# A change to a kernel

A Trainium2 kernel in Tile. Each change is traced through the code before it is run; then its result is given, and at the end why.

## The inputs

From the reference program:

~~~python
D_MODEL = 1024
BATCH = 1
SEQ = 2048
DEPTH = 1
MIX_WIDTH = D_MODEL
GLA_WIDTH = MIX_WIDTH // 2
GLA_HEADS = 4
GLA_DV = GLA_WIDTH // GLA_HEADS
GLA_DK = GLA_DV // 2
GLA_KEY_WIDTH = GLA_HEADS * GLA_DK
GATE_RANK = 16
GATE_TAU = 16.0
CHUNK = 64
FNET_WIDTH = MIX_WIDTH - GLA_WIDTH
FNET_GROUPS = 4
FNET_GDIM = FNET_WIDTH // FNET_GROUPS
LN_EPS = 1e-5
RMS_EPS = 1e-6
DEEPNORM_ALPHA = (2.0 * DEPTH) ** 0.25
DEEPNORM_BETA = (8.0 * DEPTH) ** -0.25
_SPLITS = [GLA_KEY_WIDTH,
           GLA_KEY_WIDTH,
           GLA_WIDTH,
           GATE_RANK,
           GATE_RANK,
           GLA_WIDTH,
           FNET_WIDTH,
           FNET_WIDTH]
IN_WIDTH = sum(_SPLITS)
_OFFSETS = list(np.cumsum(_SPLITS)[:-1])
kernel_name = "hybrid_gla_fnet_deepnorm_encoder"
_drawn_inputs = setup_inputs
def setup_inputs(seed: int = 0) -> dict:
    key = jax.random.key(seed)
    ks = jax.random.split(key, 12)
    x = jax.random.normal(ks[0], (BATCH, SEQ, D_MODEL), jnp.float32)
    w_in = jax.random.normal(ks[1], (DEPTH, D_MODEL, IN_WIDTH), jnp.float32) * D_MODEL ** -0.5
    v0, v1 = 2 * GLA_KEY_WIDTH, 2 * GLA_KEY_WIDTH + GLA_WIDTH
    w_in = w_in.at[:, :, v0:v1].multiply(DEEPNORM_BETA)
    w_gate_up_fwd = jax.random.normal(ks[2], (DEPTH, GATE_RANK, GLA_KEY_WIDTH), jnp.float32) * GATE_RANK ** -0.5
    b_gate_fwd = jax.random.normal(ks[3], (DEPTH, GLA_KEY_WIDTH), jnp.float32) * 0.1
    w_gate_up_bwd = jax.random.normal(ks[4], (DEPTH, GATE_RANK, GLA_KEY_WIDTH), jnp.float32) * GATE_RANK ** -0.5
    b_gate_bwd = jax.random.normal(ks[5], (DEPTH, GLA_KEY_WIDTH), jnp.float32) * 0.1
    gla_norm_g = 1.0 + 0.02 * jax.random.normal(ks[6], (DEPTH, GLA_WIDTH), jnp.float32)
    w_fnet = jax.random.normal(ks[7], (DEPTH, FNET_GROUPS, FNET_GDIM, FNET_GDIM), jnp.float32) * FNET_GDIM ** -0.5
    w_out = jax.random.normal(ks[8], (DEPTH, MIX_WIDTH, D_MODEL), jnp.float32) * (MIX_WIDTH ** -0.5 * DEEPNORM_BETA)
    ln_g = 1.0 + 0.02 * jax.random.normal(ks[9], (DEPTH, D_MODEL), jnp.float32)
    ln_b = 0.02 * jax.random.normal(ks[10], (DEPTH, D_MODEL), jnp.float32)
    return {"x": x, "w_in": w_in, "w_gate_up_fwd": w_gate_up_fwd, "b_gate_fwd": b_gate_fwd,
            "w_gate_up_bwd": w_gate_up_bwd, "b_gate_bwd": b_gate_bwd, "gla_norm_g": gla_norm_g,
            "w_fnet": w_fnet, "w_out": w_out, "ln_g": ln_g, "ln_b": ln_b}
def setup_inputs(seed=0):
    import zlib
    import numpy as np
    out = dict(_drawn_inputs(seed))
    spreads = {}
    factors = {'w_gate_up_fwd': 4.062,
     'b_gate_fwd': 8.0,
     'w_gate_up_bwd': 3.977,
     'b_gate_bwd': 8.0,
     'gla_norm_g': 8.0,
     'ln_g': 2.85,
     'ln_b': 2.921}
    for name, (base, spread) in spreads.items():
        noise = np.random.default_rng([zlib.crc32(name.encode()), seed]).standard_normal(out[name].shape)
        drawn = base * np.exp(spread * noise) if base else spread * noise
        out[name] = __import__('jax').numpy.asarray(drawn.astype(out[name].dtype))
    for name, factor in factors.items():
        out[name] = (out[name] * factor).astype(out[name].dtype)
    return out
~~~

## The kernel

This version passes the check below. Parts that the changes do not touch are left out, as marked.

~~~python
import math
from contextlib import ExitStack
import numpy as np
import concourse.bass as bass
import concourse.tile as tile
from concourse import mybir
F32 = mybir.dt.float32
F32R = mybir.dt.float32r
BF16 = mybir.dt.bfloat16
U8 = mybir.dt.uint8
I32 = mybir.dt.int32
AF = mybir.ActivationFunctionType
# ... lines 13 to 15 left out
P = 128
SEQ = 2048
DM = 1024
KB = DM // P
BLK = 256
NBLK = SEQ // BLK
NCH = SEQ // P
H = 4
TAU = 16.0
ALPHA = 2.0 ** 0.25
# ... lines 26 to 33 stand in the diff
    def __init__(self, tc, ctx, a):
        self.tc, self.nc, self.ctx, self.a = tc, tc.nc, ctx, a
    def pool(self, name, bufs=1, space=None, ctx=None):
        kw = {} if space is None else {"space": space}
        return (ctx or self.ctx).enter_context(self.tc.tile_pool(name=name, bufs=bufs, **kw))
    def split(self, hi, lo, src, lo_eng=None, hi_eng=None):
        nc = self.nc
        if hi_eng is None:
            nc.scalar.copy(out=hi, in_=src)
        else:
            hi_eng.tensor_copy(out=hi, in_=src)
        (lo_eng or nc.vector).tensor_tensor(out=lo, in0=src, in1=f32(hi), op=ALU.subtract)
    def load_w(self, tag, src, nkb, cols, eng=None):
        nc = self.nc
        w = self.wpool.tile([P, 2, nkb, cols], F32R, name=tag + "_w", tag=tag)
        for k in range(nkb):
            for c in range(0, cols, 512):
                cs = slice(c, c + 512)
                raw = self.xpool.tile([P, 512], F32, name="wraw", tag="wraw", bufs=4)
# ... lines 53 to 74 stand in the diff
        for hf in range(2):
            raw = self.xpool.tile([P, 4, BLK], F32, name="xraw", tag="xraw", bufs=2)
            nc.sync.dma_start(out=raw, in_=self.a["xt"][b, :, 4 * hf:4 * hf + 4, :])
            t = self.xpool.tile([P, 2, 4, BLK], F32R, name="xhl", tag="xhl", bufs=4)
            self.split(t[:, 0], t[:, 1], raw, lo_eng)
            halves.append(t)
        return halves
    def proj_t(self, ps, xh, w, c0):
        for k in range(KB):
            x = xh[k // 4]
            for i, (s, m) in enumerate(((0, 0), (0, 1), (1, 0))):
                self.nc.tensor.matmul(ps, w[:, s, k, c0:c0 + P], x[:, m, k % 4, :],
                                      start=(k == 0 and i == 0), stop=(k == KB - 1 and i == 2))
    def proj_n(self, ps, xh, w, t, c0, cols, ks=range(KB)):
        for k in ks:
            x = xh[k // 4]
            for i, (s, m) in enumerate(((0, 0), (0, 1), (1, 0))):
                self.nc.tensor.matmul(ps, x[:, s, k % 4, t * P:(t + 1) * P], w[:, m, k, c0:c0 + cols],
                                      start=(k == 0 and i == 0), stop=(k == KB - 1 and i == 2))
    def ps(self, tag, shape, bufs):
        return self.psum.tile(shape, F32, name=tag, tag=tag, bufs=bufs)
    def mm(self, shape):
        return self.ps("mm", shape, 4)
    def pa(self, shape):
        return self.ps("pa", shape, 2)
    def pg(self, shape):
        return self.ps("pg", shape, 2)
    def run(self):
        nc, a = self.nc, self.a
        self.const = self.pool("const")
# ... lines 105 to 111 stand in the diff
        self.q_d = [d.tile([P, 4, BLK], F32, name=f"q_d{b}") for b in range(NBLK)]
        self.oi_d = [d.tile([P, 2, 512], F32, name=f"oi_d{b}") for b in range(NBLK)]
        with ExitStack() as ctx:
            self.open_main(ctx)
            with ExitStack() as fctx:
                self.fpool = self.pool("pf", ctx=fctx)
                self.phase1()
                self.phase2()
            self.phase3()
            self.phase4()
        self.general()
    def open_main(self, ctx):
        self.mctx = ctx
        self.wpool = self.pool("wts", ctx=ctx)
# ... lines 126 to 214 stand in the diff
                nc.gpsimd.tensor_tensor(out=eo[:, 8:16], in0=u[:, 0:8], in1=u[:, 8:16], op=ALU.subtract)
                yield
                bb = u
                r = math.sqrt(0.5)
# ... lines 219 to 224 left out
                ADD, SUB = ALU.add, ALU.subtract
# ... lines 226 to 263 left out
                stt(BI(7), W2, c1, UA, SUB)
                stt(BI(3), W3, c1, UB)
# ... lines 266 to 272 stand in the diff
                        src = b4[:, :, 0:8:7, :]
# ... lines 274 to 279 stand in the diff
                m = len(ks)
                yp = self.pa([P, 2, 256])
                for i, k1 in enumerate(ks):
# ... lines 283 to 290 left out
                    seq = [(sl, off, s, mv) for sl, off in parts for s, mv in ((0, 0), (0, 1), (1, 0))]
# ... lines 292 to 296 left out
            def mixdown(g, ks, yhl, yv):
                gs = slice(g * P, (g + 1) * P)
                n = len(ks)
                if ks[0] == 0:
# ... lines 301 to 307 stand in the diff
                pq = []
# ... lines 309 to 315 stand in the diff
                nc.scalar.copy(out=qs[:, 0:n], in_=pq[0][:, 0:n])
                k0 = ks[0]
                nc.vector.tensor_tensor(out=yv[:, k0:k0 + n, :], in0=pq[1][:, 0:n], in1=qs[:, 0:n], op=ALU.add)
                nc.vector.tensor_tensor(out=yv[:, 16 - k0:16 - k0 - n:-1, ::-1], in0=pq[1][:, 0:n],
                                        in1=qs[:, 0:n], op=ALU.subtract)
            def gate_f(g, yf):
                for b in range(NBLK):
                    zf = fp.tile([P, BLK], F32, name="zfl", tag="zfl", bufs=3)
                    nc.sync.dma_start(out=zf, in_=self.zf_d[b][:, g, :])
                    yb = yf[:, b * BLK:(b + 1) * BLK]
                    nc.gpsimd.tensor_tensor(out=yb, in0=yb, in1=zf, op=ALU.mult)
                    if b % 2:
# ... lines 328 to 337 stand in the diff
                    nb = []
                    nf = fft(g + 1, nb) if g < 3 else iter(())
                    yf = fp.tile([P, SEQ], F32, name="yf", tag="yf", bufs=2)
                    yv = yf.rearrange("p (k r) -> p r k", r=16)
                    for ks in ((1, 2), (3, 4), (5, 6), (7,), (0, 8)):
                        yhl = stage2(g, bt, ks)
# ... lines 344 to 354 left out
                    bt = nb
                pend()
                yield
            def zg_all():
                for b in range(NBLK):
                    yield from zg_block(b)
            ga, gb = zg_all(), fnet_pe()
            def wvg_load():
# ... lines 363 to 373 stand in the diff
                    yield
                    if k >= 3:
                        raw, hi, lo = raws[k - 3]
                        with self.tc.issue_after(self.last_silu.ins):
# ... lines 378 to 380 left out
            la, lb, step = True, True, 0
            while la or lb:
                if step >= 18:
# ... lines 384 to 390 stand in the diff
            for _ in gw:
                pass
    def phase3(self):
        nc, a = self.nc, self.a
        V = nc.vector
        S = self.wpool.tile([P, NCH, 512], F32, name="S", tag="wC")
        self.S = S
# ... lines 398 to 402 left out
        alpha = self.const.tile([P, NCH, 4], F32, name="alpha")
        self.cend, self.cst, self.alpha = cend, cst, alpha
        ident, mf, mb, wg = self.ident, self.mf, self.mb, self.wg
        with self.tc.issue_after(self.last_silu.ins):
# ... lines 407 to 422 stand in the diff
                V.tensor_copy(out=rn[:, t, 64:96], in_=rn[:, t, 0:32])
                V.tensor_tensor(out=rn[:, t, 32:64].bitcast(F32R), in0=sl, in1=rn[:, t, 0:32], op=ALU.subtract)
            state = {}
            def pw_part(xh, t, blk):
# ... lines 427 to 436 left out
            def gates(b, blk):
# ... lines 438 to 441 left out
                for t in range(2):
                    nc.tensor.transpose(tp[0:96, t], rn[:, t], ident)
                nc.scalar.copy(out=R[0:96], in_=tp[0:96].rearrange("p t j -> p (t j)"))
# ... lines 445 to 451 stand in the diff
                    gi = g[:, 2 * i:2 * i + 2]
                    nc.scalar.activation(out=gi, in_=z, func=AF.Abs)
                    with self.tc.issue_after(self.preload.ins):
                        nc.scalar.activation(out=gi, in_=gi, func=AF.Exp, scale=-1.0)
# ... lines 456 to 461 left out
                V.tensor_tensor_scan(out=c2[0:64], data0=r2[0:64], data1=g2[0:64], initial=0.0,
                                     op0=ALU.mult, op1=ALU.add)
                V.tensor_tensor_scan(out=c2[64:128, ::-1], data0=r2[64:128, ::-1], data1=g2[64:128, ::-1], initial=0.0,
                                     op0=ALU.mult, op1=ALU.add)
# ... lines 466 to 471 stand in the diff
                V.tensor_copy(out=cmid[:, cs_], in_=cv[:, :, :, MID])
                V.tensor_copy(out=cend[0:64, cs_], in_=gv[0:64, :, :, P - 1])
# ... lines 474 to 477 left out
                nc.scalar.activation(out=eq, in_=g, func=AF.Exp, scale=1.0 / TAU)
                nc.scalar.activation(out=g, in_=g, func=AF.Exp, scale=-1.0 / TAU)
                blk["eq"], blk["ek"] = eq, g
            def scaled(o, e, ps):
# ... lines 482 to 494 stand in the diff
                ts_ = slice(t * P, (t + 1) * P)
                af = self.pa([P, 4, P])
# ... lines 497 to 503 stand in the diff
                    nc.tensor.transpose(kt[:, h], k[:, h, ts_], ident)
                at = gp.tile([P, 4, P], F32, name="at", tag="at", bufs=2)
                V.tensor_tensor(out=at, in0=af, in1=mf.rearrange("p (o i) -> p o i", o=1).broadcast_to([P, 4, P]), op=ALU.mult)
                V.copy_predicated(at.rearrange("p h i -> p (h i)"), mb, ab.rearrange("p h i -> p (h i)"))
                ks = gp.tile([P, 4, P], F32, name="ks", tag="ks", bufs=2)
                nc.scalar.copy(out=ks, in_=kt)
                blk["at"], blk["ks"] = at, ks
            def gla_b(b, t, blk):
                n = 2 * b + t
                at, ks, v = blk["at"], blk["ks"], blk["v"][t]
# ... lines 514 to 526 left out
            def alphas(b):
                n0, n1 = 2 * b, 2 * b + 1
                lo = max(n0 - 1, 0)
# ... lines 530 to 536 left out
            for b in range(NBLK):
                xh = self.load_x(b)
                rn = gp.tile([P, 2, 96], F32, name="rn", tag="rn", bufs=2)
                blk = {"v": [], "rn": rn}
                pw_part(xh, 0, blk)
                if prev:
# ... lines 543 to 548 stand in the diff
                alphas(b)
# ... lines 550 to 556 stand in the diff
                    self.chain_f(2 * b - 2, 2 * b)
                if b > 0:
# ... lines 559 to 566 stand in the diff
                if 0 < b < NBLK - 1:
                    pv_part(xh, 1, blk)
                prev = blk
            b = NBLK
            self.p4_start(prev)
# ... lines 572 to 578 stand in the diff
        V, nc = self.nc.vector, self.nc
        fl = gp.tile([P, NCH * 4], F32, name="fl")
        V.scalar_tensor_tensor(out=fl, in0=self.cend.rearrange("p n h -> p (n h)"), scalar=-1.0,
                               in1=self.cst.rearrange("p n h -> p (n h)"), op0=ALU.mult, op1=ALU.max)
        fm = gp.tile([P, 2], F32, name="fm")
        V.tensor_reduce(out=fm[:, 0:1], in_=fl, axis=mybir.AxisListType.X, op=ALU.max)
        V.tensor_scalar(out=fm[:, 1:2], in0=fm[:, 0:1], scalar1=LIMIT * TAU, scalar2=None, op0=ALU.is_gt)
        fs = self.pg([1, 1])
        one = gp.tile([P, 1], F32, name="fone")
# ... lines 588 to 590 left out
        V.tensor_copy(out=self.flag, in_=fs)
# ... lines 592 to 598 left out
        self.head = {n: self.p4_head(n) for n in (NCH - 1, NCH - 2)}
# ... lines 600 to 603 left out
        mf = d["mf"] = self.xpool.tile([P, 4, BLK], F32, name="mf4", tag="xraw", bufs=2)
# ... lines 605 to 610 left out
    def general(self):
        reg = self.nc.values_load(self.flag[0:1, 0:1], min_val=0, max_val=P)
        with self.tc.If(reg > 0):
            with ExitStack() as ctx:
                gp = self.pool("gen", ctx=ctx)
                for h in range(H):
                    self.general_head(gp, h)
            with ExitStack() as ctx:
                self.open_main(ctx)
# ... lines 620 to 625 stand in the diff
        nc, a = self.nc, self.a
        V = nc.vector
        wq = gp.tile([P, KB, 2, 64], F32, name="gwq", tag="gwq")
        wk = gp.tile([P, KB, 2, 64], F32, name="gwk", tag="gwk")
        wv = gp.tile([P, KB, P], F32, name="gwv", tag="gwv")
        wl = gp.tile([P, KB, 32], F32, name="gwl", tag="gwl")
        wz = gp.tile([33, P], F32, name="gwz", tag="gwz")
# ... lines 633 to 639 left out
        one = gp.tile([P, 1], F32, name="gone", tag="gone")
# ... lines 641 to 669 left out
            s = gp.tile([P, SEQ], F32, name="gs", tag="gs")
# ... lines 671 to 688 left out
    def chain_step(self, dst, src, n, dr):
        ds = slice(64 * dr, 64 * dr + 64)
        S = self.S
        E = self.nc.gpsimd
        E.tensor_tensor(out=S[ds, dst], in0=S[ds, dst], in1=S[ds, src], op=ALU.add)
        d3 = S[ds, dst].rearrange("p (h v) -> p h v", h=4)
        al = self.alpha[ds, n].rearrange("p (h o) -> p h o", o=1).broadcast_to([64, 4, P])
        E.tensor_tensor(out=d3, in0=d3, in1=al, op=ALU.mult)
    def chain_f(self, n0, n1):
        for n in range(max(n0 - 1, 0), min(n1 - 1, NCH - 1)):
            if n + 1 < NCH:
                self.chain_step(n + 1, n, n, 0)
    def p4_head(self, n):
        t = n % 2
# ... lines 703 to 718 stand in the diff
        V = nc.vector
        with ExitStack() as ctx:
            p4 = self.pool("p4", ctx=ctx)
            lng = p4.tile([P, DM], F32, name="lng")
# ... lines 723 to 731 left out
            def prep(n):
# ... lines 733 to 742 left out
                xr = p4.tile([P, DM], F32, name="xr", tag="xr", bufs=2)
# ... lines 744 to 761 left out
            def norm(c):
                ms = self.pg([P, 512])
                nc.tensor.matmul(ms, ones, c["shl"][:, 0], start=True, stop=False)
                nc.tensor.matmul(ms, ones, c["shl"][:, 1], start=False, stop=True)
                rs, o, zg, mix = c["sq"], c["o"], c["zg"], c["mix"]
                nc.scalar.activation(out=rs, in_=ms, func=AF.Ln, bias=e1[:, 0:1], scale=1.0)
                nc.scalar.activation(out=rs, in_=rs, func=AF.Exp, scale=-0.5)
                V.tensor_tensor(out=o, in0=o, in1=rs, op=ALU.mult)
                o3 = o.rearrange("p (h j) -> p h j", h=4)
                zgm[c["n"]] = nc.gpsimd.tensor_tensor(out=zg, in0=o3, in1=zg, op=ALU.mult)
                self.split(mix[:, 0, 0:4], mix[:, 1, 0:4], zg)
# ... lines 773 to 785 stand in the diff
                if n == 0:
                    for hf in range(2):
                        hs = slice(hf * 512, hf * 512 + 512)
                        V.scalar_tensor_tensor(out=r[:, hs], in0=r[:, hs], scalar=mv[:, 0:1], in1=lng[:, hs],
                                               op0=ALU.subtract, op1=ALU.mult)
                        V.scalar_tensor_tensor(out=r[:, hs], in0=r[:, hs], scalar=mv[:, 2:3], in1=lnb[:, hs],
                                               op0=ALU.mult, op1=ALU.add)
                        nc.sync.dma_start(out=a["out"][n * P:(n + 1) * P, hs], in_=r[:, hs])
                    return
                nc.scalar.activation(out=r, in_=r, func=AF.Identity, bias=mv[:, 3:4], scale=mv[:, 2:3])
# ... lines 796 to 814 stand in the diff
    f = lambda n: np.asarray(inp[n])
    x = f("x")[0]
# ... lines 817 to 827 left out
    wg = np.zeros((97, 4, 2, 64), np.float32)
# ... lines 829 to 859 left out
~~~

## The check

Each version is built for the chip and then run in the instruction-level simulator with its race detector on. The run must end, and the outputs must be finite and agree with the reference within bounds. A version can fail by a data race, a semaphore race, a deadlock, NaN or inf, wrong values, a read of memory that it has not written, or a refusal by the build. The simulator fills memory that was never written with NaN and refuses most reads of bytes that still belong to an earlier tile. Tile gives a tile its slot at its first write; tiles of one tag take their slots in the order in which the code first writes them, while other ready work may be reordered; a deadlock over slots is found when the kernel is built.

## Change 1, to the kernel above

~~~diff
--- before.py
+++ after.py
@@ -26,8 +26,11 @@
 LN_EPS = 1e-5
 RMS_EPS64 = 64e-6
 MID = 63
+WARM = 0
 LIMIT = 28.0
-CAP = math.exp(LIMIT + 1.0)
+NS = 6
+AT = (9, 5, 3, 1)
+CAP = (LIMIT + 1.0) * TAU
 def f32(ap):
     return ap.bitcast(F32)
 class Kern:
@@ -53,22 +56,6 @@
                 nc.sync.dma_start(out=raw, in_=src[:, k, cs])
                 self.split(w[:, 0, k, cs], w[:, 1, k, cs], raw, eng, eng)
         return w
-    def load_first(self):
-        nc, a = self.nc, self.a
-        w = self.wpool.tile([P, 2, KB, 512], F32R, name="wA_w", tag="wA")
-        halves = []
-        for hf in range(2):
-            xr = self.xpool.tile([P, 4, BLK], F32, name="xraw", tag="xraw", bufs=2)
-            t = self.xpool.tile([P, 2, 4, BLK], F32R, name="xhl", tag="xhl", bufs=4)
-            halves.append(t)
-            for k in range(4):
-                kb = 4 * hf + k
-                nc.sync.dma_start(out=xr[:, k], in_=a["xt"][0, :, kb, :])
-                wr = self.xpool.tile([P, 512], F32, name="wraw", tag="wraw", bufs=4)
-                nc.sync.dma_start(out=wr, in_=a["w_u"][:, kb, :])
-                self.split(t[:, 0, k], t[:, 1, k], xr[:, k])
-                self.split(w[:, 0, kb], w[:, 1, kb], wr)
-        return halves, w
     def load_x(self, b, lo_eng=None):
         nc = self.nc
         halves = []
@@ -105,7 +92,7 @@
         self.dram = self.pool("scr", space=DRAM)
         self.psum = self.pool("psum", space=PSUM)
         d = self.dram
-        self.u_d = [d.tile([P, 512], F32, name=f"u_d{n}") for n in range(NCH)]
+        self.u_d = [d.tile([P, 2, 512], F32, name=f"u_d{b}") for b in range(NBLK)]
         self.zf_d = [d.tile([P, 4, BLK], F32, name=f"zf_d{b}") for b in range(NBLK)]
         self.zg_d = [d.tile([P, 4, BLK], F32, name=f"zg_d{b}") for b in range(NBLK)]
         self.mf_d = d.tile([P, 4, SEQ], F32, name="mf_d")
@@ -126,89 +113,258 @@
         self.xpool = self.pool("xs", ctx=ctx)
     def phase1(self):
         nc, a = self.nc, self.a
+        V, G = nc.vector, nc.gpsimd
+        ADD, SUB = ALU.add, ALU.subtract
         with ExitStack() as ctx:
             st = self.pool("p1", ctx=ctx)
-            x0, wu = self.load_first()
+            wt = {}
+            raw_w = self.wpool.tile([P, 2, 4, 4, BLK], F32, name="raww", tag="wA")
+            big = [self.wpool.tile([P, 4, 2, 4, BLK], F32R, name=t + "_s", tag=t) for t in ("wC", "wB")]
+            for t, cs in zip(big, (((0, 1), (0, 2), (0, 6), (0, 5)), ((1, 6), (1, 5), (0, 3), (1, 3)))):
+                for j, c in enumerate(cs):
+                    wt[c] = [t[:, j, i] for i in range(2)]
+            for j, c in enumerate((1, 2)):
+                wt[1, c] = [self.fpool.tile([P, 4, BLK], F32R, name="w4", tag=f"h{2 * j + i}") for i in range(2)]
+            W = lambda u, c, i: wt[u, c][i]
+            RW = lambda u, q: raw_w[:, u, q]
+            src = (a["w_u"], a["w_zf"])
+            def w_load(u, q):
+                nc.sync.dma_start(out=RW(u, q), in_=src[u][:, q // 2 * 4:q // 2 * 4 + 4, q % 2 * BLK:(q % 2 + 1) * BLK])
+            def w_split(u, c, raw, eng=None):
+                self.split(W(u, c, 0), W(u, c, 1), raw, eng)
+            ts = {}
+            def w_sums(u):
+                E, eng = (G, G) if u else (V, None)
+                t = ts[u] = [[(st if u else self.fpool).tile([P, 2, BLK], F32, name="ws", tag=f"t{n}") for n in (2, 3)],
+                             [self.xpool.tile([P, 2, BLK], F32, name="ws", tag="wraw", bufs=4) for _ in range(2)]]
+                r = lambda q, h: RW(u, q)[:, 2 * h:2 * h + 2]
+                def sub(o, x, y):
+                    E.tensor_tensor(out=o, in0=x, in1=y, op=SUB)
+                for h in range(2):
+                    sub(t[h][0], r(1, h), r(0, h))
+                    sub(t[h][1], r(3, h), t[h][0])
+                yield
+                w_half(u, 6, 1, eng)
+                yield
+                w_half(u, 5, 0, eng)
+                for h in range(2):
+                    sub(t[h][0], r(3, h), r(1, h))
+                    sub(t[h][1], t[h][1], r(2, h))
+                w_split(u, 3, RW(u, 3), eng)
+                yield
+                yield
+                w_half(u, 7, 0, eng)
+                yield
+                w_half(u, 4, 1, eng)
+                yield
+            def w_half(u, c, o, eng):
+                for h in range(2):
+                    ks = slice(2 * h, 2 * h + 2)
+                    self.split(W(u, c, 0)[:, ks], W(u, c, 1)[:, ks], ts[u][h][o], eng)
+            cnt = [0, 0]
+            def slot(dt=F32R):
+                i = cnt[0] % NS
+                cnt[0] += 1
+                return (self.xpool if i < 4 else st).tile([P, 2, 4, BLK], dt, name="x", tag="xhl" if i < 4 else "xh2",
+                                                          bufs=4 if i < 4 else NS - 4)
+            def quad_x(p, q):
+                return a["xt"][2 * p + q // 2][:, q % 2 * 4:q % 2 * 4 + 4]
+            def x_raw(p, q, load=True):
+                i = cnt[1] % 4
+                cnt[1] += 1
+                t = (self.xpool if i < 2 else st).tile([P, 4, BLK], F32, name="xraw", tag="xraw", bufs=2)
+                if load:
+                    nc.sync.dma_start(out=t, in_=quad_x(p, q))
+                return t
+            def x_split(x, c, raw):
+                if c not in x:
+                    x[c] = slot()
+                self.split(x[c][:, 0], x[c][:, 1], raw)
+            def x_sum(o, i, j, op=SUB):
+                V.tensor_tensor(out=o, in0=i, in1=j, op=op)
+            def x_rest(x, a11, a12, a21, a22):
+                x_sum(a21, a21, a22, ADD)
+                x_sum(a11, a21, a11)
+                x_split(x, 6, a11)
+                x_split(x, 5, a21)
+                x_sum(a21, a22, a11)
+                x_sum(a12, a12, a11)
+                yield
+                x_split(x, 3, a12)
+                yield
+                x_split(x, 7, a21)
+                yield
+                x_split(x, 4, a22)
+                yield
+            def x_prep(p, x):
+                a11 = x_raw(p, 0)
+                x_split(x, 1, a11)
+                yield
+                a12 = x_raw(p, 1)
+                x_split(x, 2, a12)
+                yield
+                yield from x_rest(x, a11, a12, x_raw(p, 2), x_raw(p, 3))
+            def first(x, xn):
+                x[1] = slot()
+                a11 = x_raw(0, 0, False)
+                for k in range(4):
+                    nc.sync.dma_start(out=RW(0, 0)[:, k], in_=a["w_u"][:, k, 0:BLK])
+                    nc.sync.dma_start(out=a11[:, k], in_=a["xt"][0, :, k])
+                    self.split(W(0, 1, 0)[:, k], W(0, 1, 1)[:, k], RW(0, 0)[:, k])
+                    self.split(x[1][:, 0, k], x[1][:, 1, k], a11[:, k], None, V if k == 0 else None)
+                w_load(1, 0)
+                w_split(1, 1, RW(1, 0))
+                a12 = x_raw(0, 1)
+                for u in range(2):
+                    w_load(u, 2)
+                yield 0, 1
+                x_split(x, 2, a12)
+                for u in range(2):
+                    w_split(u, 2, RW(u, 2))
+                an = x["n"] = slot(F32)
+                nc.sync.dma_start(out=an[:, 0], in_=quad_x(1, 0))
+                a21 = x_raw(0, 2)
+                a22 = x_raw(0, 3)
+                for u in range(2):
+                    w_load(u, 1)
+                    w_load(u, 3)
+                    if u == 0:
+                        nc.sync.dma_start(out=an[:, 1], in_=quad_x(1, 1))
+                yield 0, 2
+                x_split(xn, 1, an[:, 0])
+                yield 1, 1
+                x_split(xn, 2, an[:, 1])
+                ws = [w_sums(u) for u in range(2)]
+                for w in ws:
+                    next(w)
+                yield 1, 2
+                xr = x_rest(x, a11, a12, a21, a22)
+                for i in ORDER:
+                    if i != 5:
+                        next(xr)
+                    if i == 7:
+                        t = self.wpool.tile([P, 4, 2, 4, BLK], F32R, name="wA_s", tag="wA")
+                        for j, c in enumerate(((0, 7), (1, 7), (0, 4), (1, 4))):
+                            wt[c] = [t[:, j, i] for i in range(2)]
+                    for w in ws:
+                        next(w)
+                    yield 0, i
+            def second(x):
+                yield from x_rest(x, *[x_raw(1, q) for q in range(4)])
+            ORDER = (6, 5, 3, 7, 4)
+            def product(u, c, x):
+                ps = self.mm([P, 2, BLK])
+                w, xc = wt[u, c], [x[c][:, i] for i in range(2)]
+                s_, m_ = (xc, w) if u == 0 else (w, xc)
+                for i in range(2):
+                    for k in range(4):
+                        for j, (s, m) in enumerate(((0, 0), (0, 1), (1, 0))):
+                            nc.tensor.matmul(ps[:, i], s_[s][:, k, i * P:(i + 1) * P], m_[m][:, k],
+                                             start=(k == 0 and j == 0), stop=(k == 3 and j == 2))
+                return ps
+            acc = {}
+            def tmp(p, u, n):
+                if p == 1 and n == 0:
+                    acc[p, u, n] = xs[0]["n"][:, 0, 2 * u:2 * u + 2]
+                else:
+                    acc[p, u, n] = (st if u else self.fpool).tile([P, 2, BLK], F32, name=f"t{u}{n}", tag=f"t{n}")
+            def store(u, n, p, i, j):
+                t = acc.pop((p, u, n))
+                if u:
+                    nc.scalar.activation(out=t, in_=t, func=AF.Silu)
+                    nc.sync.dma_start(out=self.zf_d[2 * p + i][:, 2 * j:2 * j + 2], in_=t)
+                else:
+                    nc.sync.dma_start(out=self.u_d[2 * p + i][:, :, j * BLK:(j + 1) * BLK], in_=t)
+            def run(u, c, p, x):
+                ps = product(u, c, x)
+                T = lambda n: acc[p, u, n]
+                if c == 1:
+                    tmp(p, u, 0)
+                    nc.scalar.copy(out=T(0), in_=ps)
+                elif c == 2:
+                    tmp(p, u, 1)
+                    V.tensor_tensor(out=T(1), in0=ps, in1=T(0), op=ADD)
+                    store(u, 1, p, 0, 0)
+                elif c in (6, 7):
+                    V.tensor_tensor(out=T(0), in0=ps, in1=T(0), op=ADD)
+                    if c == 7:
+                        G.tensor_tensor(out=T(2), in0=T(2), in1=T(0), op=ADD)
+                        store(u, 2, p, 1, 1)
+                elif c == 5:
+                    tmp(p, u, 2)
+                    tmp(p, u, 3)
+                    nc.scalar.copy(out=T(2), in_=ps)
+                    G.tensor_tensor(out=T(3), in0=T(2), in1=T(0), op=ADD)
+                elif c == 3:
+                    V.tensor_tensor(out=T(3), in0=ps, in1=T(3), op=ADD)
+                    store(u, 3, p, 0, 1)
+                else:
+                    V.tensor_tensor(out=T(0), in0=T(0), in1=ps, op=SUB)
+                    store(u, 0, p, 1, 0)
+            NP = NBLK // 2
+            xs = [{} for _ in range(NP)]
+            both = lambda p, cs: [(u, c, p) for c in cs for u in range(2)]
+            for p, c in first(xs[0], xs[1]):
+                for u in range(2):
+                    run(u, c, p, xs[p])
             self.gn = self.const.tile([P, 4], F32, name="gn")
             nc.sync.dma_start(out=self.gn, in_=a["gn"])
-            wz = self.load_w("wB", a["w_zf"], KB, 512)
-            for b in range(NBLK):
-                xh = x0 if b == 0 else self.load_x(b)
-                pu = [self.mm([P, 512]) for _ in range(2)]
-                if b == 0:
-                    for k in range(KB):
-                        for t in range(2):
-                            self.proj_n(pu[t], xh, wu, t, 0, 512, (k,))
-                for t in range(2):
-                    ps = pu[t]
-                    if b > 0:
-                        self.proj_n(ps, xh, wu, t, 0, 512)
-                    us = st.tile([P, 512], F32, name="us", tag="us", bufs=3)
-                    nc.vector.tensor_copy(out=us, in_=ps)
-                    nc.sync.dma_start(out=self.u_d[2 * b + t], in_=us)
-                zs = st.tile([P, 4, BLK], F32, name="zs", tag="zs", bufs=2)
-                for c in range(4):
-                    ps = self.mm([P, BLK])
-                    self.proj_t(ps, xh, wz, c * P)
-                    nc.scalar.activation(out=zs[:, c], in_=ps, func=AF.Silu)
-                nc.sync.dma_start(out=self.zf_d[b], in_=zs)
-                if b == 3:
-                    self.wzg = self.load_w("wC", a["w_zg"], KB, 512)
-                if b == 5:
-                    ident = self.ident = self.const.tile([P, P], F32, name="ident")
-                    nc.sync.dma_start(out=ident, in_=a["ident"])
-                    mf = self.mf = self.const.tile([P, P], F32, name="mf")
-                    nc.sync.dma_start(out=mf, in_=a["maskf"])
-                    mb = self.mb = self.const.tile([P, 512], U8, name="mb")
-                    nc.vector.tensor_scalar(out=mb.rearrange("p (h i) -> p h i", h=4),
-                                            in0=mf.rearrange("p (o i) -> p o i", o=1).broadcast_to([P, 4, P]),
-                                            scalar1=0.0, scalar2=None, op0=ALU.is_equal)
-                    wgr = self.xpool.tile([97, 512], F32, name="wgr", tag="wraw", bufs=4)
-                    wg = self.wg = self.const.tile([98, 512], F32R, name="wg")
-                    wgl = self.xpool.tile([97, 512], F32R, name="wgl", tag="wraw", bufs=4)
-                    nc.sync.dma_start(out=wgr, in_=a["wg"])
-                    nc.scalar.copy(out=wg[0:97], in_=wgr)
-                    nc.vector.tensor_tensor(out=wgl, in0=wgr, in1=f32(wg[0:97]), op=ALU.subtract)
-                    nc.vector.tensor_copy(out=wg[64:96], in_=f32(wgl[64:96]))
-                    wlo_d = self.dram.tile([1, 512], F32, name="wlo_d")
-                    nc.sync.dma_start(out=wlo_d, in_=f32(wgl[96:97]))
-                    nc.sync.dma_start(out=f32(wg[97:98]), in_=wlo_d)
-                if b == 4:
-                    cs = self.xpool.tile([P, 2, P], F32, name="cs", tag="wraw", bufs=4)
-                    nc.sync.dma_start(out=cs, in_=a["cs"])
-                    wf = self.xpool.tile([P, 512], F32, name="wf", tag="wraw", bufs=4)
-                    nc.sync.dma_start(out=wf, in_=a["wf"])
-                    wcs = self.wcs = self.fpool.tile([P, 2, 2, 512], F32R, name="wcs")
-                    for i in range(2):
-                        ps = self.pa([P, 512])
-                        nc.tensor.matmul(ps, cs[:, i], wf, start=True, stop=True)
-                        self.split(wcs[:, i, 0], wcs[:, i, 1], ps)
+            nxt = second(xs[1])
+            for p in range(1, NP):
+                for _ in nxt:
+                    pass
+                nxt = x_prep(p + 1, xs[p + 1]) if p + 1 < NP else iter(())
+                order = ((1, 2) if p > 1 else ()) + ORDER
+                seq = both(p, order)
+                if p == NP - 1:
+                    seq = seq[:4] + [(0, 6, p), (0, 5, p), (1, 6, p), (1, 5, p)] + seq[8:]
+                for n, (u, c, _) in enumerate(seq):
+                    run(u, c, p, xs[p])
+                    if len(seq) - n in AT:
+                        next(nxt, None)
+                    if p == NP - 1 and (u, c) == (1, 6):
+                        self.wzg = self.load_w("wC", a["w_zg"], KB, 512)
+                if p == 1:
+                    self.consts()
+    def consts(self):
+        nc, a = self.nc, self.a
+        ident = self.ident = self.const.tile([P, P], F32, name="ident")
+        nc.sync.dma_start(out=ident, in_=a["ident"])
+        mf = self.mf = self.const.tile([P, P], F32, name="mf")
+        nc.sync.dma_start(out=mf, in_=a["maskf"])
+        mb = self.mb = self.const.tile([P, 512], U8, name="mb")
+        nc.vector.tensor_scalar(out=mb.rearrange("p (h i) -> p h i", h=4),
+                                in0=mf.rearrange("p (o i) -> p o i", o=1).broadcast_to([P, 4, P]),
+                                scalar1=0.0, scalar2=None, op0=ALU.is_equal)
+        wgr = self.xpool.tile([97, 512], F32, name="wgr", tag="wraw", bufs=4)
+        wg = self.wg = self.const.tile([98, 512], F32R, name="wg")
+        wgl = self.xpool.tile([97, 512], F32R, name="wgl", tag="wraw", bufs=4)
+        nc.sync.dma_start(out=wgr, in_=a["wg"])
+        nc.scalar.copy(out=wg[0:97], in_=wgr)
+        nc.vector.tensor_tensor(out=wgl, in0=wgr, in1=f32(wg[0:97]), op=ALU.subtract)
+        nc.vector.tensor_copy(out=wg[64:96], in_=f32(wgl[64:96]))
+        wlo_d = self.dram.tile([1, 512], F32, name="wlo_d")
+        nc.sync.dma_start(out=wlo_d, in_=f32(wgl[96:97]))
+        nc.sync.dma_start(out=f32(wg[97:98]), in_=wlo_d)
     def phase2(self):
         nc, a = self.nc, self.a
         with ExitStack() as ctx:
             fp = self.pool("p2", ctx=ctx)
-            et = self.wpool.tile([P, 2, 9, 384], F32R, name="et", tag="wB")
-            for k in range(9):
-                raw = self.xpool.tile([P, 384], F32, name="eraw", tag="wraw", bufs=4)
-                nc.sync.dma_start(out=raw, in_=a["etab"][:, k])
-                self.split(et[:, 0, k], et[:, 1, k], raw)
-            wcs = self.wcs
-            def zg_block(b):
-                xh = self.load_x(b, nc.gpsimd)
-                for c in range(4):
-                    zs = fp.tile([P, BLK], F32, name="zs2", tag="zs2", bufs=4)
-                    ps = self.mm([P, BLK])
-                    self.proj_t(ps, xh, self.wzg, c * P)
-                    self.last_silu = nc.scalar.activation(out=zs, in_=ps, func=AF.Silu)
-                    nc.scalar.activation(out=zs, in_=zs, func=AF.Copy, scale=self.gn[:, c:c + 1])
-                    nc.sync.dma_start(out=self.zg_d[b][:, c], in_=zs)
-                    yield
+            cw = self.xpool.tile([P, 768], F32, name="cw", tag="xraw", bufs=2)
+            cs, wf = cw[:, 0:256].rearrange("p (i c) -> p i c", i=2), cw[:, 256:768]
+            nc.sync.dma_start(out=cs, in_=a["cs"])
+            nc.sync.dma_start(out=wf, in_=a["wf"])
+            wcs = [[self.fpool.tile([P, 512], F32R, name="wcs", tag=f"t{2 * i + j}") for j in range(2)] for i in range(2)]
+            for i in range(2):
+                ps = self.pa([P, 512])
+                nc.tensor.matmul(ps, cs[:, i], wf, start=True, stop=True)
+                self.split(wcs[i][0], wcs[i][1], ps)
             fw = self.wpool.tile([P, 56, P], F32, name="fw", tag="wA")
             def fft(g, out):
                 V = nc.vector
                 u = fw[:, 16 * (g % 2):16 * (g % 2) + 16]
-                for n in range(NCH):
-                    nc.sync.dma_start(out=u[:, n], in_=self.u_d[n][:, g * P:(g + 1) * P])
+                for b in range(NBLK):
+                    nc.sync.dma_start(out=u[:, 2 * b:2 * b + 2], in_=self.u_d[b][:, :, g * P:(g + 1) * P])
                 eo = fw[:, 32:48]
                 tm = fw[:, 48:56]
                 V.tensor_tensor(out=eo[:, 0:8], in0=u[:, 0:8], in1=u[:, 8:16], op=ALU.add)
@@ -266,7 +422,7 @@
                 stt(BI(5), W3, c1, UB, SUB)
                 b4 = bb.rearrange("p (i k) c -> p i k c", k=8)
                 for i, (lo, st) in enumerate(((1, 1), (3, 1), (5, 1), (0, 7))):
-                    t = fp.tile([P, 2, 4, P], F32R, name="bhl", tag="bhl", bufs=4)
+                    t = self.fpool.tile([P, 2, 4, P], F32R, name="bhl", tag=f"h{i}")
                     if i < 3:
                         src = b4[:, :, lo:lo + 2, :]
                     else:
@@ -274,6 +430,24 @@
                     self.split(t[:, 0].rearrange("p (i k) c -> p i k c", k=2),
                                t[:, 1].rearrange("p (i k) c -> p i k c", k=2), src)
                     out.append(t)
+                    yield
+            bt0 = []
+            for _ in fft(0, bt0):
+                pass
+            et = self.wpool.tile([P, 2, 9, 384], F32R, name="et", tag="wB")
+            for k in range(9):
+                raw = self.xpool.tile([P, 384], F32, name="eraw", tag="wraw", bufs=4)
+                nc.sync.dma_start(out=raw, in_=a["etab"][:, k])
+                self.split(et[:, 0, k], et[:, 1, k], raw)
+            def zg_block(b):
+                xh = self.load_x(b, nc.gpsimd)
+                for c in range(4):
+                    zs = fp.tile([P, BLK], F32, name="zs2", tag="zs2", bufs=4)
+                    ps = self.mm([P, BLK])
+                    self.proj_t(ps, xh, self.wzg, c * P)
+                    self.last_silu = nc.scalar.activation(out=zs, in_=ps, func=AF.Silu)
+                    nc.scalar.activation(out=zs, in_=zs, func=AF.Copy, scale=self.gn[:, c:c + 1])
+                    nc.sync.dma_start(out=self.zg_d[b][:, c], in_=zs)
                     yield
             def stage2(g, bt, ks):
                 yhl = fp.tile([P, 2, 2, 256], F32R, name="yhl", tag="yhl", bufs=2)
@@ -301,7 +475,7 @@
                     pp = self.pg([P, 2, P])
                     seq = [(i, s, mv) for i in range(2) for s, mv in ((0, 0), (0, 1), (1, 0))]
                     for j, (i, s, mv) in enumerate(seq):
-                        nc.tensor.matmul(pp, wcs[:, i, s, gs], yhl[:, mv, 0:2, i * P:(i + 1) * P],
+                        nc.tensor.matmul(pp, wcs[i][s][:, gs], yhl[:, mv, 0:2, i * P:(i + 1) * P],
                                          start=(j == 0), stop=(j == 5))
                     nc.scalar.copy(out=yv[:, 0:9:8, :], in_=pp)
                     return
@@ -309,7 +483,7 @@
                 for i in (1, 0):
                     pp = self.pg([P, 2, P])
                     for j, (s, mv) in enumerate(((0, 0), (0, 1), (1, 0))):
-                        nc.tensor.matmul(pp[:, 0:n], wcs[:, i, s, gs], yhl[:, mv, 0:n, i * P:(i + 1) * P],
+                        nc.tensor.matmul(pp[:, 0:n], wcs[i][s][:, gs], yhl[:, mv, 0:n, i * P:(i + 1) * P],
                                          start=(j == 0), stop=(j == 2))
                     pq.append(pp)
                 qs = fp.tile([P, 2, P], F32, name="qs", tag="qs")
@@ -328,10 +502,8 @@
                         bs = slice((b - 1) * BLK, (b + 1) * BLK)
                         nc.sync.dma_start(out=self.mf_d[:, g, bs], in_=yf[:, bs])
             def fnet_pe():
-                bt = []
-                for _ in fft(0, bt):
-                    pass
-                for _ in range(5):
+                bt = bt0
+                for _ in range(WARM):
                     yield
                 pend = None
                 for g in range(4):
@@ -363,11 +535,11 @@
                 w = self.wvg = self.wpool.tile([P, 2, KB, 544], F32R, name="wA_w", tag="wA")
                 raws = []
                 for k in range(KB + 4):
-                    if k < KB:
+                    if 0 < k <= KB:
                         raw = self.xpool.tile([P, 512], F32, name="wraw", tag="wraw", bufs=4)
-                        nc.sync.dma_start(out=raw, in_=a["w_vg"][:, k, 0:512])
-                        raws.append((raw, w[:, 0, k, 0:512], w[:, 1, k, 0:512]))
-                    elif k == KB:
+                        nc.sync.dma_start(out=raw, in_=a["w_vg"][:, k - 1, 0:512])
+                        raws.append((raw, w[:, 0, k - 1, 0:512], w[:, 1, k - 1, 0:512]))
+                    elif k == 0:
                         raw = self.xpool.tile([P, KB, 32], F32, name="wraw", tag="wraw", bufs=4)
                         nc.sync.dma_start(out=raw, in_=a["w_vg"][:, :, 512:544])
                         raws.append((raw, w[:, 0, :, 512:544], w[:, 1, :, 512:544]))
@@ -384,7 +556,7 @@
                     next(gw, 0)
                 if la:
                     la = next(ga, 0) is None
-                for _ in range(2 if step > 5 else 1):
+                for _ in range(2 if step > WARM else 1):
                     if lb:
                         lb = next(gb, 0) is None
                 step += 1
@@ -407,16 +579,15 @@
             self.preload = nc.scalar.preload_act_table_set("natural_log_exp_and_others")
         self.px = self.pool("px", ctx=self.mctx)
         wvg = self.wvg
-        wqk = self.load_w("wB", a["w_qk"], KB, 512)
         with ExitStack() as ctx:
             gp = self.pool("p3", ctx=ctx)
             rst = gp.tile([P, 2, 512], BF16, name="rst")
-            nc.vector.memset(rst, 1.0)
+            nc.gpsimd.memset(rst, 1.0)
             rv = rst.rearrange("p t (s j) -> p (t s) j", j=P)
-            nc.vector.memset(rv[0:64, :, 0:1], 0.0)
-            nc.vector.memset(rv[64:128, :, P - 1:P], 0.0)
+            nc.gpsimd.memset(rv[0:64, :, 0:1], 0.0)
+            nc.gpsimd.memset(rv[64:128, :, P - 1:P], 0.0)
             one = gp.tile([P, 1], F32, name="one")
-            nc.vector.memset(one, 1.0)
+            nc.gpsimd.memset(one, 1.0)
             def gate_evac(pg_, t, rn):
                 sl = pg_[:, 240:272]
                 nc.scalar.copy(out=rn[:, t, 0:32].bitcast(F32R), in_=sl)
@@ -445,7 +616,7 @@
                 g = gp.tile([P, 4, BLK], F32, name="g", tag="g", bufs=2)
                 zs = []
                 for i in range(2):
-                    z = self.pg([P, 2, BLK])
+                    z = self.mm([P, 2, BLK])
                     for h in range(2):
                         hh = 2 * i + h
                         nc.tensor.matmul(z[:, h], wg[:, hh * P:(hh + 1) * P], R, start=True, stop=True)
@@ -466,6 +637,7 @@
                 c8 = c.rearrange("p h (t j) -> p (h t) j", j=P)
                 g8 = g.rearrange("p h (t j) -> p (h t) j", j=P)
                 V.tensor_tensor(out=g8, in0=c8, in1=c8[:, :, MID:MID + 1].broadcast_to([P, 8, P]), op=ALU.subtract)
+                V.tensor_scalar(out=g8, in0=g8, scalar1=-CAP, scalar2=CAP, op0=ALU.max, op1=ALU.min)
                 cv = c.rearrange("p h (t j) -> p t h j", j=P)
                 gv = g.rearrange("p h (t j) -> p t h j", j=P)
                 cs_ = slice(2 * b, 2 * b + 2)
@@ -482,13 +654,12 @@
                 for par in range(2):
                     for dr in range(2):
                         ds = slice(64 * dr, 64 * dr + 64)
-                        V.scalar_tensor_tensor(out=o[ds, par::2], in0=e[ds, par::2], scalar=CAP,
-                                               in1=ps[64 * par:64 * par + 64], op0=ALU.min, op1=ALU.mult)
+                        V.tensor_tensor(out=o[ds, par::2], in0=e[ds, par::2], in1=ps[64 * par:64 * par + 64], op=ALU.mult)
                 return o
-            def qk(xh, c0):
+            def qk(xh, c0, w):
                 ps = self.mm([P, 2, BLK])
                 for i in range(2):
-                    self.proj_t(ps[:, i], xh, wqk, c0 + i * P)
+                    self.proj_t(ps[:, i], xh, w, c0 + i * P)
                 return ps
             def gla_a(b, t, blk):
                 q, k = blk["q"], blk["k"]
@@ -497,7 +668,6 @@
                 ab = self.pa([P, 4, P])
                 for h in range(4):
                     nc.tensor.matmul(af[:, h], k[0:64, h, ts_], q[0:64, h, ts_], start=True, stop=True)
-                for h in range(4):
                     nc.tensor.matmul(ab[:, h], k[64:128, h, ts_], q[64:128, h, ts_], start=True, stop=True)
                 kt = self.pg([P, 4, P])
                 for h in range(4):
@@ -543,6 +713,8 @@
                     gla_a(b - 1, 0, prev)
                 pw_part(xh, 1, blk)
                 if b == 0:
+                    wqk = self.load_w("wB", a["w_qk"], KB, 512)
+                if b == 0:
                     pv_part(xh, 0, blk)
                     pv_part(xh, 1, blk)
                 gates(b, blk)
@@ -550,7 +722,10 @@
                 if prev:
                     gla_b(b - 1, 0, prev)
                     gla_a(b - 1, 1, prev)
-                qps = qk(xh, 0)
+                if b == NBLK - 1:
+                    kps = qk(xh, 256, wqk)
+                    blk["k"] = scaled(gp.tile([P, 4, BLK], F32, name="kp", tag="kp"), blk["ek"], kps)
+                qps = qk(xh, 0, wqk)
                 blk["q"] = scaled(self.px.tile([P, 4, BLK], F32, name="qp", tag="qp", bufs=2), blk["eq"], qps)
                 if prev:
                     gla_b(b - 1, 1, prev)
@@ -559,8 +734,9 @@
                     pv_part(xh, 0, blk)
                 if b == NBLK - 1:
                     pv_part(xh, 1, blk)
-                kps = qk(xh, 256)
-                blk["k"] = scaled(gp.tile([P, 4, BLK], F32, name="kp", tag="kp"), blk["ek"], kps)
+                if b < NBLK - 1:
+                    kps = qk(xh, 256, wqk)
+                    blk["k"] = scaled(gp.tile([P, 4, BLK], F32, name="kp", tag="kp"), blk["ek"], kps)
                 blk["oi"] = self.px.tile([P, 2, 512], F32, name="oi", tag="oi", bufs=2)
                 if b < NBLK - 1:
                     nc.sync.dma_start(out=self.q_d[b], in_=blk["q"])
@@ -572,7 +748,6 @@
             for t in range(2):
                 gla_a(b - 1, t, prev)
                 gla_b(b - 1, t, prev)
-                self.outp(self.head[NCH - 1 - t], [4, 5, 6, 7])
             self.chain_f(2 * b - 2, 2 * b)
             self.find_range(gp)
     def find_range(self, gp):
@@ -620,6 +795,8 @@
                 self.px = self.pool("px0", ctx=ctx)
                 self.S = self.wpool.tile([P, NCH, 512], F32, name="S0", tag="wC")
                 self.nc.vector.memset(self.S, 0.0)
+                for b in range(NBLK):
+                    self.nc.sync.dma_start(out=self.q_d[b], in_=self.S[:, 0:2].rearrange("p n (h t) -> p (n h) t", h=2))
                 self.p4_start()
                 self.phase4()
     def general_head(self, gp, h):
@@ -703,16 +880,15 @@
         mix = self.xpool.tile([P, 2, 8, P], F32R, name="mix", tag="xhl", bufs=4)
         self.split(mix[:, 0, 4:8], mix[:, 1, 4:8], self.blks[n // 2]["mf"][:, :, t * P:(t + 1) * P])
         return {"mix": mix}
-    def outp(self, c, ebs, halves=(0, 1)):
+    def outp(self, c, ebs, halves=(0, 1), cuts=((0, 512), (512, 512))):
         nc = self.nc
         w = self.wof if ebs[0] >= 4 else self.wog
         if ebs[0] >= 4:
-            c["y"] = [self.mm([P, 512]) for _ in range(2)]
-        for hf in halves:
-            y = c["y"][hf]
+            c.setdefault("y", []).extend((self.mm([P, cuts[i][1]]), *cuts[i]) for i in halves)
+        for y, lo, m in c["y"][halves[0]:halves[-1] + 1]:
             for eb in ebs:
-                for i, (s, m) in enumerate(((0, 0), (0, 1), (1, 0))):
-                    nc.tensor.matmul(y, c["mix"][:, s, eb], w[:, m, eb % 4, hf * 512:hf * 512 + 512],
+                for i, (s, v) in enumerate(((0, 0), (0, 1), (1, 0))):
+                    nc.tensor.matmul(y, c["mix"][:, s, eb], w[:, v, eb % 4, lo:lo + m],
                                      start=(eb == 4 and i == 0), stop=(eb == 3 and i == 2))
     def phase4(self):
         nc, a = self.nc, self.a
@@ -773,13 +949,15 @@
             def finish(n, c):
                 xr = c["xr"]
                 r = p4.tile([P, DM], F32, name="r", tag="r", bufs=2)
-                st = p4.tile([P, 2, 6], F32, name="st", tag="st", bufs=2)
-                for hf, y in enumerate(c["y"]):
-                    hs = slice(hf * 512, hf * 512 + 512)
+                st = p4.tile([P, 4, 6], F32, name="st", tag="st", bufs=2)
+                w = min(m for _, _, m in c["y"])
+                for y, lo, m in c["y"]:
+                    hs = slice(lo, lo + m)
                     V.scalar_tensor_tensor(out=r[:, hs], in0=xr[:, hs], scalar=ALPHA, in1=y, op0=ALU.mult, op1=ALU.add)
-                    V.bn_stats(out=st[:, hf], in_=r[:, hs])
+                    for i in range(lo // w, (lo + m) // w):
+                        V.bn_stats(out=st[:, i], in_=r[:, i * w:i * w + w])
                 mv = p4.tile([P, 4], F32, name="mv", tag="mv", bufs=2)
-                V.bn_aggr(out=mv[:, 0:2], in_=st)
+                V.bn_aggr(out=mv[:, 0:2], in_=st[:, 0:DM // w])
                 nc.scalar.activation(out=mv[:, 2:3], in_=mv[:, 1:2], func=AF.Ln, bias=e1[:, 1:2], scale=1.0)
                 nc.scalar.activation(out=mv[:, 2:3], in_=mv[:, 2:3], func=AF.Exp, scale=-0.5)
                 V.scalar_tensor_tensor(out=mv[:, 3:4], in0=mv[:, 0:1], scalar=-1.0, in1=mv[:, 2:3], op0=ALU.mult, op1=ALU.mult)
@@ -796,19 +974,22 @@
                 V.tensor_tensor(out=r, in0=r, in1=lng, op=ALU.mult)
                 nc.gpsimd.tensor_tensor(out=r, in0=r, in1=lnb, op=ALU.add)
                 nc.sync.dma_start(out=a["out"][n * P:(n + 1) * P, :], in_=r)
-            cur = prep(NCH - 1)
-            first = True
+            self.outp(self.head[NCH - 1], [4, 5, 6, 7])
+            cur, h = prep(NCH - 1), self.head[NCH - 2]
+            self.outp(h, [4, 5, 6, 7], (0,))
+            norm(cur)
+            self.outp(h, [4, 5, 6, 7], (1,))
             for n in range(NCH - 1, -1, -1):
                 nxt = prep(n - 1) if n > 0 else None
                 if "y" not in cur:
-                    self.outp(cur, [4, 5, 6, 7])
-                if first:
-                    norm(cur)
-                    first = False
+                    if n > 0:
+                        self.outp(cur, [4, 5, 6, 7])
+                    else:
+                        self.outp(cur, [4, 5, 6, 7], (0, 1, 2), ((0, 512), (512, 256), (768, 256)))
                 self.outp(cur, [0, 1, 2, 3], (0,))
                 if nxt:
                     norm(nxt)
-                self.outp(cur, [0, 1, 2, 3], (1,))
+                self.outp(cur, [0, 1, 2, 3], range(1, len(cur["y"])))
                 finish(n, cur)
                 cur = nxt
 def _layout(inp):
~~~

### Trace

1. Hunks in order.
- Constants: `WARM`, `NS`, `AT`; `CAP` becomes 29·16 = 464, an exponent bound instead of a factor.
- `load_first` goes; `u_d` becomes eight `[P,2,512]` DRAM tiles.
- `phase1` is rewritten as a seven-product block multiplication. Tags: `wA`,`wB`,`wC`; `h0..h3`,`t0..t3` in `fpool`; `t*`,`xh2`,`xraw` in `st`; `xhl`,`xraw`,`wraw` in `xpool`; PSUM `mm`. `consts` is split off.
- `phase2`: `cw` in `xraw`, `wcs` in `t0..t3`, `bhl` in `h0..h3`, `fft(0)` first, `et` later, `wvg_load` order rotated.
- `phase3`: gpsimd memsets, `z` in `mm`, clamp of `g8`, `wqk` loaded in the loop, matmul interleave, early k at the last block, head `outp` removed.
- `general` fills `q_d`; `outp`/`finish`/`phase4` take cuts.

2. Algebra. `quad_x(p,q)` gives A11,A12 (block 2p) and A21,A22 (block 2p+1); `RW(u,q)` gives B11,B12,B21,B22. `x_rest`: a21=A21+A22=S1; a11=S1−A11=S2; after splits 6 and 5, a21=A22−S2=A11−A21=S3, a12=A12−S2=S4. `w_sums`: T1=B12−B11, T2=B22−T1, then T3=B22−B12, T4=T2−B21. Products: 1=A11B11, 2=A12B21, 6=S2T2, 5=S1T1, 3=S4B22, 7=S3T3, 4=A22T4.
`run`: T0=M1; T1=M2+M1=C11; T0+=M6; T2=M5, T3=M5+T0; T3+=M3=C12; T0+=M7, T2+=T0=C22; T0−M4=C21. These are the Winograd formulas, and `store` places (0,0),(0,1),(1,1),(1,0) accordingly. Values hold.

3. Layout. For u=0 the stationary operand is x, so `ps[:, i]` is token tile i by 256 columns, stored to `u_d[2p+i][:, :, j*BLK:...]`; `fft` reads `u[:, 2b:2b+2]` from it, so token tile 2b+t lands at index 2b+t. For u=1 weights are stationary, `ps[:, i]` is column tile i by 256 tokens, stored at `2j:2j+2`. Both match. Each `ps` is one 2 KiB bank; group i=1 starts after group i=0 ended, so clearing the bank's bits harms no open sum (the Trainium skill, PSUM page).

4. Generator counts in `first`. Each `w_sums` is advanced once, then five times: six yields exist (sums, 6, 5+3, bare, 7, 4). `xr` is advanced at 6, 3, 7, 4: four yields. No StopIteration. Weight 6 is split before `yield 0, 6`, 3 at the step of 5, 7 at i=7 after `wt[0,7]` and its fellows are assigned. All fourteen keys exist: four in each of `wC`, `wB`, `wA_s`, two in `h*`.

5. Does a slot cycle arise on `t2`/`t3`? The `ws` tiles hold tags `t2`,`t3` (bufs 1), and `run` for c==5, p=0 writes `acc` tiles of those tags, while `w_half(u,7,0)` and `w_half(u,4,1)` are traced afterwards and still read `ws`. The copy `nc.scalar.copy(out=T(2), in_=ps)` must wait for the first of those splits, and the add that first writes T(3) for the second. They need `wA_s`, whose slot frees when `raww` is finished: sums and `w_split(u, 3, ...)`, which write `wB`, free from the start. None needs an accumulator, an x slot or PSUM. The scheduler can place that ready work ahead of the blocked copy. First-write order per tag is still ws, then acc. No cycle.

6. x slots. `NS`=6: indices 0–3 `xhl`, 4–5 `xh2`. First pair: x1, x2, n, xn1 fill `xhl`; xn2, x6 fill `xh2`; x5 takes x1's slot, x3 takes x2's, x7 would nominally meet `n`, which lives as `acc[1,u,0]` until p=1 stores C21. Slots come from a free pool, and xn1 is free after the (1,1) products, which precede (0,6); x4 follows x5. Later y3,y7,y4 cycle through three slots, z1 waits for y3's products. Requests and consumption run in the same order 1,2,6,5,3,7,4. Closes.
`n` itself: `an[:,0]` and `an[:,1]` are fully loaded, then split; T(0) of p=1 overwrites `[:,0,2u:2u+2]` after tracked reads, disjoint for the two u. `second` reloads raw x.

7. Raw tiles: four `xraw` per pair, released after split 4; the next pair's DMA waits. At p=1, seq length 10 gives `next` at n=1,5,7,9; the loop head drains the rest before p=2. Last pair: the swap leaves (0,6),(0,5),(1,6), after which all `wC` weights (0,1),(0,2),(0,6),(0,5) are used, and `wzg` is loaded into `wC`. Good.

8. Engine rules. `G.tensor_tensor` touches only SBUF; each Vector op has one PSUM input. Silu runs in SBUF. Matmul tiles are F32R written by `split`; `n` is F32 and is never a matmul operand.

9. Space in bytes, phase 1: wpool 34816+2·32768=100352; xpool 32768+8192+8192=49152; `fpool` 16384+8192=24576; `st` 16384+8192+8192=32768. Sum 206848. The earlier phase 2: 100352+49152, `wcs` 8192, `p2` printed tiles 49152 (`bhl` 16384, `yhl` 8192, `yf` 16384, `zs2` 4096, `zfl` 3072, `qs` 1024): 206848 too, with the same const pool, and it fitted. New phase 2 moves 16384 from `p2` to `fpool`: unchanged. Fits.

10. Phase 2. `wcs` `[P,512]` equals a `t` slot; u=0 accumulators are stored by then. `cw` is 3072 of 4096 bytes. `bhl` i of group g+1 waits for stage 2 readers of group g, as four same-sized slots require. `wvg_load`: k=0..8 makes nine raws, `raws[k-3]` ends at index 8. Each raw is paired with its own destination.

11. Phase 3. Clamp ±464 before exp(±g/16) bounds factors by e^29, product about e^58, finite in fp32. `cend` now reads clamped `gv`, but `find_range` compares with 448, below 464, so the flag still rises. `wqk` is assigned at b=0 before `qk`. Early `kp` at b=7 comes after `gla_a(b - 1, 1, prev)`, the last reader of the old k. af and ab are separate `pa` banks, so interleaved row tiles do not share one bank. Two `z` tiles in `mm` are read and released.

12. Phase 4. Heads 15 and 14 hold two `mm` banks each, four of four, as they did before. n=0 takes three after `finish(1)`. `outp` slices: (0,) gives [0:1], range(1,2) gives [1:2], range(1,3) gives [1:3]. `finish` at n=0: w=256, indices 0,1 | 2 | 3, all four read; otherwise `st[:, 0:2]`. The body of `prep` is left out; that it takes its dict from `self.head` is implied by the old `"y" not in cur`. In `general`, the `q_d` view `[P,4,256]` comes from zeroed S.

13. Weighing: no fault found. The riskiest access is the `t2`/`t3` reuse before the late `w_half` reads, closed by `wA_s` depending only on `raww`'s readers. Residual risk is hidden lines and slightly larger rounding in the sums. The forecast is a pass.

Verdict before the run: it passes the check (chance of passing: 86 in 100).

### Result

The version passed the check.

## Why change 1 passed

A near version deadlocked:

~~~text
DeadlockException: Deadlock detected!
Tile ws_355 (needed by I-359, InstTensorTensor from kernel.py::142) is waiting for a slot of tag 'wraw' of pool 'xs' (bufs=4); all of that tag's slots are held by t00_313, t10_340, ws_347, ws_348.
Tile wA_s_627 (needed by I-632, InstTensorCopy from kernel.py::45) is waiting for a slot of tag 'wA' of pool 'wts' (bufs=1); all of that tag's slots are held by raww_116.
Tile t02_533 (needed by I-535, InstTensorCopy from kernel.py::296) is waiting for a slot of tag 't2' of pool 'pf' (bufs=1); all of that tag's slots are held by ws_345.
[cut]
~~~

From that version to this one:

~~~diff
--- before.py
+++ after.py
@@ -222,5 +222,5 @@
                 for u in range(2):
                     w_split(u, 2, RW(u, 2))
-                an = slot(F32)
+                an = x["n"] = slot(F32)
                 nc.sync.dma_start(out=an[:, 0], in_=quad_x(1, 0))
                 a21 = x_raw(0, 2)
@@ -266,5 +266,5 @@
             def tmp(p, u, n):
                 if p == 1 and n == 0:
-                    acc[p, u, n] = self.xpool.tile([P, 2, BLK], F32, name=f"t{u}{n}", tag="wraw", bufs=4)
+                    acc[p, u, n] = xs[0]["n"][:, 0, 2 * u:2 * u + 2]
                 else:
                     acc[p, u, n] = (st if u else self.fpool).tile([P, 2, BLK], F32, name=f"t{u}{n}", tag=f"t{n}")
~~~

The place most likely to break was the slot supply behind the weight sums. `w_sums` puts two of its four `ws` tiles per `u` under `tag="wraw", bufs=4`, so the two values of `u` fill all four slots.

The near version also took p=1's T(0) from `wraw`. Its message shows `t00_313` and `t10_340` holding two slots, `ws_347` and `ws_348` the other two, and `ws_355` waiting. These T(0) tiles are written at `yield 1, 1`, before the sums, and are released only at p=1's product 4. That product needs weight (u,4) in `wA_s`, which waits for `raww_116`. `raww` is still to be read by the sums that lack `ws_355`: a cycle. The wait of `t02_533` on `ws_345` hangs off it, since `w_half(u, 7, 0)` still reads that half and writes into `wA_s`.

Here `acc[p, u, n] = xs[0]["n"][:, 0, 2 * u:2 * u + 2]` reuses bytes already split by `x_split(xn, 1, an[:, 0])`, so no `wraw` slot is taken. The price, one `xhl` slot held until p=1's last store, is met by the other three. The rule is the stated slot rule with the code's `bufs=4`; the message confirms it.

On a chip. No chip run of this version is shown, and a pass in the simulator leaves that open.

The trace in hindsight. The forecast was right. Steps 5 and 6 decided it: 5 traced `wA_s` back to the readers of `raww`, and 6 saw that `n` lives on as `acc[1,u,0]` with three `xhl` slots left. No step that the verdict rests on is false. Step 7 is loose in one detail: the four raw tiles are not all held until split 4, since `a11` is last read before split 3, `a12` by split 3 and `a21` by split 7; only `a22` is read by split 4. The gap is that step 5 listed only tags `t2`,`t3` for the sums and never counted `wraw`, where two tiles for each of two `u` fill four slots exactly; its finding that the sums need no accumulator holds only because T(0) is not in that tag. Step 12 rested on the left-out body of `prep`. The pass settles its doubt there, and step 13's on rounding, for the inputs run.

To carry over. When a long-lived accumulator shares a tag with temporaries, count that tag's slots at the moment the temporaries are first written, and check that the accumulator's release does not depend on them.
